# Two layers of a hybrid attention, retention, SSD and gated feed-forward block

A Trainium2 kernel in raw Bass, and a series of changes to it. Each change is traced through the code, then its result is given.

The kernel keeps 512 latent and 128 context tokens in `x` and runs `layer_loop` for two trips, each of which starts with an all-engine barrier that clears every semaphore. The sync queue streams weight slabs into the two `raw` buffers; the scalar engine rounds each one after the `load_ada` slabs into `w_hi` and the vector engine puts the remainder into `w_lo`, so that `three` can form each product from three matmuls. The tensor engine works through eight PSUM banks, which the scalar and vector engines empty, while gpsimd does elementwise work such as `rope`. Within a layer counting semaphores order the work between engines: `hi_ready`, `lo_ready`, `gate_done`, `up_done`, `back_done`, `act_ready` and `res_added` rise once per slab or half, and waits inside device loops add a multiple of the loop index to their threshold. `back_done`, `up_done` and `res_added` start each layer at `START`, and waits on them carry the same term.

## The inputs

The reference program's inputs, by name, type and shape:

~~~text
x_prompt: float32 [1, 128, 1024]
x_sample: float32 [1, 512, 1024]
cache_gqa_k: float32 [1, 2, 128, 2, 64]
cache_gqa_v: float32 [1, 2, 128, 2, 64]
cache_swa_k: float32 [1, 2, 128, 2, 64]
cache_swa_v: float32 [1, 2, 128, 2, 64]
state_ret: float32 [1, 2, 2, 4, 64, 64]
state_ssd: float32 [1, 2, 2, 4, 64, 128]
c: float32 [1, 1024]
c_ctx: float32 [1024]
ada_w: float32 [2, 1024, 6144]
ada_b: float32 [2, 6144]
w_in: float32 [2, 1024, 3080]
ret_decay: float32 [2, 2, 4]
ret_gn_g: float32 [2, 256]
gqa_q_norm: float32 [2, 64]
gqa_k_norm: float32 [2, 64]
ssd_conv_w: float32 [2, 3, 768]
ssd_conv_b: float32 [2, 768]
ssd_dt_bias: float32 [2, 2, 4]
ssd_a_log: float32 [2, 2, 4]
ssd_d: float32 [2, 4]
ssd_norm_g: float32 [2, 256]
swa_sink: float32 [2, 4]
w_out: float32 [2, 1024, 1024]
ln1_g: float32 [2, 1024]
ln1_b: float32 [2, 1024]
w_ffn_in: float32 [2, 1024, 5632]
w_ffn_out: float32 [2, 2816, 1024]
ln2_g: float32 [2, 1024]
ln2_b: float32 [2, 1024]
~~~

## The kernel

This version passes the check below. Parts that the changes do not touch are left out, as marked.

~~~python
from contextlib import ExitStack
import numpy as np
import concourse.bass as bass
from concourse import mybir
F32 = mybir.dt.float32
F32R = mybir.dt.float32r
ACT = mybir.ActivationFunctionType
ALU = mybir.AluOpType
AX = mybir.AxisListType.X
DM, DEPTH, HD, P = 1024, 2, 64, 128
CTX, LAT = 128, 512
TOK = CTX + LAT
NT = TOK // P
LT = LAT // P
CT = LT
KD = DM // P
HALF = TOK // 2
GRID_W = 64
THETA = 10000.0
DFF = -(-(8 * DM) // (3 * 256)) * 256
NFF = DFF // P
IN_W = 3080
NMOD = 6 * DM // P
ALPHA = (2.0 * DEPTH) ** 0.25
SCALE = HD ** -0.5
NEG = -1.0e30
GRID = LAT + 3 * P
IN_SLABS = [("x", [(1792, 2048)], False), ("b", [(2048, 2304)], False), ("c", [(2304, 2560)], False),
# ... lines 29 to 31 left out
NIN = len(IN_SLABS)
FF_PARTS = [8, 8, 6]
NADA = NMOD // 2
RAW_COLS = KD * 264
GROUPS_BEFORE = [0]
for _, _, _tok in IN_SLABS:
    GROUPS_BEFORE.append(GROUPS_BEFORE[-1] + (NT if _tok else 4))
K_OUT = NIN
K_FF = [K_OUT + KD]
K_DN = []
# ... lines 42 to 44 left out
K_ALL = K_FF[-1]
CONSTS = [("ident", P), ("ones", P), ("upper", P), ("lower", P), ("supper", P), ("slower", P), ("before", P),
# ... lines 47 to 51 left out
CONST_COLS = _n
def constants():
    out = np.zeros((P, CONST_COLS), np.float32)
    def put(name, a):
        lo, hi = CONST_AT[name]
        out[:, lo:hi] = a
# ... lines 58 to 80 left out
def build(nc, x_prompt, x_sample, cache_gqa_k, cache_gqa_v, cache_swa_k, cache_swa_v, state_ret, state_ssd,
# ... lines 82 to 85 left out
    x_hold = nc.dram_tensor("x_hold", (P, NT * DM), F32, kind="Internal").ap()
# ... lines 87 to 89 left out
    def at(offset, name, cols, dt=F32, rows=P):
        assert name not in names and offset + cols * 4 <= room, (name, offset + cols * 4, room)
        names.add(name)
        return nc.alloc_sbuf_tensor_at(name, [rows, cols], dt, offset=offset)
    def fixed(name, cols, dt=F32, rows=P):
        nonlocal base
        t = at(base, name, cols, dt, rows)
        base += cols * 4 + 31 & ~31
        return t
# ... lines 99 to 124 left out
    def region(start):
        here = [arena + start]
        def put(name, cols, dt=F32, rows=P):
            t = at(here[0], name, cols, dt, rows)[:]
            here[0] += cols * 4 + 31 & ~31
            return t
        return put, here
# ... lines 132 to 138 left out
    PAD = TOK + 4
    CON = LAT + 2
# ... lines 141 to 204 left out
    NP = max(FF_PARTS)
# ... lines 206 to 218 left out
    def k_(name):
        lo, hi = CONST_AT[name]
        return cst[:, lo:hi]
    ident, ones, upper, lower = k_("ident"), k_("ones"), k_("upper"), k_("lower")
    ps = ctx.enter_context(nc.psum_tensor("ps", [P, 8 * 512], F32))[:]
    bank = [ps[:, 512 * b:512 * (b + 1)] for b in range(8)]
    sems = {}
    def sem(name):
        sems[name] = ctx.enter_context(nc.semaphore(name))
        return sems[name]
# ... lines 229 to 315 left out
    alo_ready = sem("alo_ready")
    out_sent = sem("out_sent")
    dve_step = sem("dve_step")
    act_step = sem("act_step")
    pool_step = sem("pool_step")
    y_sent = sem("y_sent")
    numbers = sorted(s.num for s in sems.values())
    assert numbers[-1] - numbers[0] == len(numbers) - 1
    with nc.Block() as block:
        @block.sync
        def _(sp):
            sp.dma_start(cst[:], consts).then_inc(start_in, 16)
            sp.dma_start(x[:, 0:LT, :], x_sample[0].rearrange("(t p) d -> p t d", p=P)).then_inc(start_in, 16)
            sp.dma_start(x[:, CT, :], x_prompt[0]).then_inc(start_in, 16)
            sp.wait_ge(start_in, 48)
    def slab(t, nk, cols):
        return t[:, 0:nk * cols].rearrange("p (k c) -> p k c", k=nk)
    START = 1
    PARAM_DMAS = 26
    SENDS = 5
    layer_loop = nc.Fori(0, DEPTH)
    l = layer_loop.__enter__()
    nc.all_engine_barrier(sems_to_clear=range(numbers[0], numbers[-1] + 1))
    with nc.Block() as block:
        @block.sync
        def _(sp):
            n_param = [0]
            def param(out, in_):
                sp.dma_start(out, in_).then_inc(params_in, 16)
                n_param[0] += 1
            def lrow(a):
                return a[bass.ds(l, 1), :]
            param(prow[0:8, :], c[0].rearrange("(k p) -> k p", p=P))
            param(prow[8:16, :], c_ctx.rearrange("(k p) -> k p", p=P))
            param(prow[16:64, :], ada_b.rearrange("l (k p) -> (l k) p", p=P)[bass.ds(l * NMOD, NMOD), :])
            param(prow[64:82, :], ssd_conv_w.rearrange("l k (m p) -> (l k m) p", p=P)[bass.ds(l * 18, 18), :])
            param(prow[82:88, :], ssd_conv_b.rearrange("l (m p) -> (l m) p", p=P)[bass.ds(l * 6, 6), :])
            ada_v = ada_w.rearrange("l (k p) c -> p (l k) c", p=P)
            def load(s, out, in_, owner, value, first=True):
                if value > 0 and first:
                    sp.wait_ge(owner, value)
                sp.dma_start(out, in_).then_inc(raw_in[s % 2], 16)
            def load_ada(s):
                load(s, slab(raw[s % 2], KD, 256), ada_v[:, bass.ds(l * KD, KD), s * 256:(s + 1) * 256],
                     ada_used, s - 1)
# ... lines 361 to 414 left out
            for part, nf in enumerate(FF_PARTS):
                with sp.Fori(0, (nf) // 2) as pair:
                    i = pair * 2
                    for b in range(2):
                        sp.wait_ge(lo_ready, i + (K_FF[part] + b - 1))
                        dst = raw[b][:, 0:KD * 2 * P].rearrange("p (k u c) -> p k u c", k=KD, u=2)
                        for u in range(2):
# ... lines 422 to 428 left out
                with sp.Fori(0, (KD) // 2) as pair:
                    m = pair * 2
                    for b in range(2):
                        sp.wait_ge(lo_ready, m + (K_DN[part] + b - 1))
                        sp.dma_start(slab(raw[b], nf, P),
                                     dn_v[:, bass.ds(l * NFF + first_ff, nf), bass.ds(m * P + b * P, P)]
                                     ).then_inc(raw_in[b], 16)
                first_ff += nf
        def raw_count(k):
            total = 16 * (NADA // 2)
            for q in range(k % 2, k + 1, 2):
                if q < NIN:
                    total += 16 * len(IN_SLABS[q][1])
                elif any(K_FF[i] <= q < K_DN[i] for i in range(len(FF_PARTS))):
                    total += 32
                else:
                    total += 16
            return total
        def slab_size(k):
            if k < NIN:
                return KD * sum(b - a for a, b in IN_SLABS[k][1])
            for i, nf in enumerate(FF_PARTS):
                if K_FF[i] <= k < K_DN[i]:
                    return KD * 2 * P
                if K_DN[i] <= k < K_FF[i + 1]:
                    return nf * P
            return KD * P
        def slab_read(eng, k):
            if k < NIN:
                return eng.wait_ge(in_done, GROUPS_BEFORE[k + 1])
            if k < K_FF[0]:
                return eng.wait_ge(back_done, 2 * (k - K_OUT + 1) + START)
            ff = 0
            for i, nf in enumerate(FF_PARTS):
                if k < K_DN[i]:
                    return eng.wait_ge(up_done, 2 * (ff + k - K_FF[i] + 1) + START)
                if k < K_FF[i + 1]:
                    return eng.wait_ge(back_done, 2 * ((i + 1) * KD + k - K_DN[i] + 1) + START)
                ff += nf
        def split_hi(eng, k, i=None, read=None, before=0):
            n, b = slab_size(k), k % 2
            if i is None:
                eng.wait_ge(raw_in[b], raw_count(k))
                if k >= 2:
                    slab_read(eng, k - 2)
            else:
                per_slab = raw_count(k + 2) - raw_count(k)
                eng.wait_ge(raw_in[b], i * (per_slab // 2) + raw_count(k))
                eng.wait_ge(read, i * 2 + before)
            eng.activation(w_hi[b][:, 0:n], raw[b][:, 0:n], ACT.Copy).then_inc(hi_ready, 1)
        def split_lo(eng, k, i=None):
            n, b = slab_size(k), k % 2
            eng.wait_ge(hi_ready, k + 1 if i is None else i + (k + 1))
            eng.tensor_tensor(w_lo[b][:, 0:n], raw[b][:, 0:n], w_hi[b][:, 0:n].bitcast(F32),
                              ALU.subtract).then_inc(lo_ready, 1)
        items = [(t, h) for t in range(NT) for h in range(4)]
        def keys_of(kind, t):
            if t == CT:
                return [(LAT, P, [CT])]
            if kind == "g":
                return [(0, LAT, [0, 1, 2, 3]), (TOK, P, [5])]
            a, b = max(t - 1, 0), min(t + 1, LT - 1)
            return [(a * P, (b + 1 - a) * P, list(range(a, b + 1))), (TOK, P, [5])]
        def key_count(kind, t):
            return sum(len(v) for _, _, v in keys_of(kind, t))
        has_b = [[key_count(kind, t) > 4 for t, h in items] for kind in "wg"]
        nb_before = [[sum(hb[:i]) for i in range(len(items) + 1)] for hb in has_b]
        NI = len(items)
        @block.tensor
        def _(pe):
            freed = {}
            def take(b, by, value):
                if b in freed:
                    pe.wait_ge(*freed[b])
                freed[b] = (by, value)
            pe.sem_inc(back_done, START)
            pe.sem_inc(up_done, START)
            pe.wait_ge(params_in, 16 * PARAM_DMAS)
            take(4, params_ready, 1)
            pe.transpose(bank[4][:, 0:88], prow[:], ident[0:88, 0:88]).then_inc(params_turned, 1)
            pe.wait_ge(cond_ready, 1)
            take(5, mod_ready, 1)
            for s in range(NADA):
# ... lines 512 to 519 left out
            def to_features(n, source):
                for k in range(KD):
                    i = n * KD + k
                    take(4 + k % 2, fm_mid, i + 1)
                    take(6 + k % 2, fm_mid, i + 1)
                    for t in range(LT):
                        pe.transpose(bank[4 + k % 2][:, t * P:(t + 1) * P], source(t, k), ident)
                    pe.transpose(bank[6 + k % 2][:, 0:P], source(CT, k), ident).then_inc(fm_turned, 1)
            def x_tile(t, k):
                return x[:, t, k * P:(k + 1) * P]
            to_features(0, x_tile)
            pe.wait_ge(h_ready, KD)
            def three(out, a_h, a_l, b_h, b_l, first, last):
                pe.matmul(out, a_h, b_h, start=first, stop=False)
                pe.matmul(out, a_h, b_l, start=False, stop=False)
                return pe.matmul(out, a_l, b_h, start=False, stop=last)
# ... lines 536 to 562 left out
            def project_all(ks):
                for k in ks:
                    project(k)
# ... lines 566 to 588 left out
            for r in range(2):
                pe.wait_ge(xw_ready, r + 1)
                pe.wait_ge(st_ready, 5)
                for t in ([0, 1, 2] if r == 0 else [3, 2, 1]):
                    n_upd += 1
# ... lines 594 to 606 left out
            for t in range(NT):
# ... lines 608 to 623 left out
                if t < CT:
                    if t == 0:
                        pe.wait_ge(st_ready, 6 + 8)
                    take(3, y_out, t + 1)
                    for r in range(2):
# ... lines 629 to 675 left out
                def turn(i):
                    t, h = items[i]
                    n, nk = kind * NI + i, key_count(name, t)
                    pe.wait_ge(probs_ready, n + 1)
                    take(4, pTa_ready, n + 1)
                    for z in range(nk):
                        if z == 4:
                            take(5, pTb_ready, nb_before[kind][i] + 1)
                        out = bank[4][:, z * P:(z + 1) * P] if z < 4 else bank[5][:, 0:P]
                        last = pe.transpose(out, probs[:, i % 2, z * P:(z + 1) * P], ident)
                    last.then_inc(pT_done, 1)
# ... lines 687 to 715 left out
            for h in range(4):
# ... lines 717 to 744 left out
                pe.matmul(bank[2][:, h * HD:(h + 1) * HD], rctx[:, h, :],
                          r_v[:, CT, h * HD:(h + 1) * HD], start=True, stop=True).then_inc(ret_o, 1)
            pe.wait_ge(ret_kd, 2)
            take(7, ret_sto, 1)
# ... lines 749 to 758 left out
            def back_product(n, k0, nk, src_h, src_l):
                with pe.Fori(0, (KD) // 2) as pair:
                    i = pair * 2
                    for b in range(2):
                        wh, wl = slab(w_hi[b], nk, P), slab(w_lo[b], nk, P)
                        pe.wait_ge(lo_ready, i + (k0 + b + 1))
                        for half in range(2):
                            cols = slice(half * HALF, (half + 1) * HALF)
                            for q in range(nk):
                                last = three(bank[2 * b + half][:, 0:HALF], wh[:, q, :], wl[:, q, :],
                                             src_h[:, q, cols], src_l[:, q, cols], q == 0, q == nk - 1)
                            last.then_inc(back_done, 1)
                        pe.wait_ge(back_ready, i * 2 + 2 * (n * KD + b + 1))
                        pe.wait_ge(res_added, i + (n * KD + b + START))
                        for t in range(LT):
                            pe.transpose(bank[4][:, t * P:(t + 1) * P], back[:, b, t * P:(t + 1) * P], ident)
                        pe.transpose(bank[5][:, 0:P], back[:, b, LAT:TOK], ident).then_inc(back_turned, 1)
            back_product(0, K_OUT, KD, h_hi, h_lo)
            pe.wait_ge(ln_out, NT)
            to_features(2, x_tile)
            pe.wait_ge(h_ready, 3 * KD)
            first_ff = 0
            for part, nf in enumerate(FF_PARTS):
                k0 = K_FF[part]
                with pe.Fori(0, (nf) // 2) as pair:
                    i = pair * 2
                    for b in range(2):
                        wh = w_hi[b][:, 0:KD * 2 * P].rearrange("p (k u c) -> p k u c", k=KD, u=2)
                        wl = w_lo[b][:, 0:KD * 2 * P].rearrange("p (k u c) -> p k u c", k=KD, u=2)
                        pe.wait_ge(lo_ready, i + (k0 + b + 1))
                        f = first_ff + b
                        for u in range(2):
                            for half in range(2):
                                pe.wait_ge(silu_ready if u == 0 else act_ready, i * 2 + (2 * f + 1 + half))
                                for q in range(KD):
                                    cols = slice(half * HALF, (half + 1) * HALF)
                                    last = three(bank[2 * u + half][:, 0:HALF], wh[:, q, u, :], wl[:, q, u, :],
                                                 h_hi[:, q, cols], h_lo[:, q, cols], q == 0, q == KD - 1)
                                last.then_inc(gate_done if u == 0 else up_done, 1)
                first_ff += nf
                pe.wait_ge(alo_ready, first_ff)
                back_product(part + 1, K_DN[part], nf, a_hi, a_lo)
        @block.scalar
        def _(ac):
            def act(out, in_, func=ACT.Copy, **kw):
                return ac.activation(out, in_, func, **kw)
            def send(out, in_):
                ac.dma_start(out, in_).then_inc(out_sent, 16)
            ac.sem_inc(silu_ready, 2)
            ac.wait_ge(params_ready, 1)
            act(cond[:], pcol[:, 0:16], ACT.Silu).then_inc(cond_ready, 1)
            act(dec[:, 0, :], decay[:], ACT.Exp).then_inc(ret_a, 1)
            ac.wait_ge(ret_d, 1)
            act(dec[:, 2, :], dec[:, 1, :], ACT.Ln).then_inc(ret_a, 1)
            split_hi(ac, 0)
            def middle(n, shift, scale):
                for k in range(KD):
                    i, b = n * KD + k, k % 2
                    ac.wait_ge(fm_turned, i + 1)
                    if i >= 2:
                        ac.wait_ge(h_ready, i - 1)
                    if shift is None:
                        act(hmid[:, b, 0:LAT], bank[4 + b])
                        act(hmid[:, b, LAT:TOK], bank[6 + b][:, 0:P]).then_inc(fm_mid, 1)
# ... lines 823 to 887 left out
            ac.wait_ge(decays_dve, 1)
            for n, i in enumerate((10, 11, 12)):
                act(small[:, 13 + n, :], small[:, i, :], ACT.Exp).then_inc(decays_act, 1)
            for n in range(2 * NT):
                ac.wait_ge(seg_done, n + 1)
                if n >= 1:
                    ac.wait_ge(pr_ready, n)
                act(seg, bank[1 + n % 2], ACT.Exp).then_inc(seg_exp, 1)
                if n == 0:
                    ac.wait_ge(st_ready, 14)
                    ac.dma_start(new_ssd[0, bass.ds(l, 1)].rearrange("l r (g h) p n -> (l h p) r g n", g=2),
                                 sst_out.rearrange("p (r g n) -> p r g n", r=2, g=2)).then_inc(sst_sent, 16)
            ac.wait_ge(ssd_gated, 1)
            act(small[:, 17, 0:NT], small[:, 16, 0:NT], ACT.Ln).then_inc(rms_act, 1)
            ac.wait_ge(rms_act, 1)
            act(small[:, 18, 0:NT], small[:, 17, 0:NT], ACT.Exp, scale=-0.5).then_inc(rms_act, 1)
            ac.wait_ge(mix_ready, 1)
            for k in range(8, NIN):
                split_hi(ac, k + 1)
                leave(k)
            ac.wait_ge(g_rms, 1)
# ... lines 909 to 929 left out
                    if has_b[kind][i]:
                        n = kind * NI + i
                        ac.wait_ge(pT_done, n + 1)
                        if n >= 2:
                            ac.wait_ge(o_done, n - 1)
                        act(pT[:, i % 2, 4, :], bank[5][:, 0:P]).then_inc(pTb_ready, 1)
            for i, (new, src) in enumerate(((new_swa_k, w_qk[:, CT, 256:384]), (new_swa_v, w_v[:, CT, :]),
                                            (new_gqa_k, g_qk[:, CT, 256:384]), (new_gqa_v, g_v[:, CT, :]))):
                send(new[0, bass.ds(l, 1)].rearrange("l s h d -> s (l h d)"), src)
            ac.wait_ge(o_out, 2 * NT)
            for r in range(2):
                for j in range(2):
                    lg = 8 + 2 * r + j
                    if r == 0:
                        act(rqd[:, r, j, :], k_("row"), ACT.Exp, scale=dec[:, 3, lg:lg + 1]).then_inc(ret_a, 1)
# ... lines 945 to 948 left out
            act(kexp, kexp, ACT.Exp).then_inc(ret_a, 1)
            for h in range(4):
                ac.wait_ge(ret_d, 4 + h)
                act(toep, toep, ACT.Exp).then_inc(ret_a, 1)
            ac.wait_ge(ret_st, 1)
            act(rst_out[0:HD], bank[7][0:HD, :]).then_inc(ret_sto, 1)
            ac.wait_ge(ret_sto, 1)
            send(new_ret[0, bass.ds(l, 1)].rearrange("l r h d e -> d (l r h) e"),
                 rst_out[0:HD].rearrange("p (n e) -> p n e", n=8))
            ac.wait_ge(ret_d, 8)
            act(rstat[:, 2, :], rstat[:, 1, :], ACT.Ln).then_inc(ret_a, 1)
            ac.wait_ge(ret_a, 12)
            act(rstat[:, 3, :], rstat[:, 2, :], ACT.Exp, scale=-0.5).then_inc(ret_a, 1)
            ac.wait_ge(mix_ready, 4)
            middle(1, None, None)
            def come_back(n, k0, gate):
                def one(i, j, k):
                    if i is None:
                        if k + 1 < K_ALL:
                            split_hi(ac, k + 1)
                    else:
                        split_hi(ac, k + 1, i, back_done, 2 * (n * KD + j) + START)
                    b = j % 2
                    tile = mod[:, gate + j, :] if i is None else mod[:, bass.ds(i + (gate + j), 1), :]
                    act(gates[:, b:b + 1, :] if i is not None else gates[:, b, :], tile).then_inc(gates_ready, 1)
                    ready = n * KD + j + 1
                    ac.wait_ge(gates_ready, ready if i is None else i + ready)
                    for half in range(2):
                        need = 2 * (n * KD + j) + half + 1
                        ac.wait_ge(back_done, need + START if i is None else i * 2 + (need + START))
                        src = bank[2 * b + half]
                        if half == 0:
                            last = act(back[:, b, 0:HALF], src[:, 0:HALF], ACT.Copy, scale=gates[:, b, 0:1])
                        else:
                            act(back[:, b, HALF:LAT], src[:, 0:LAT - HALF], ACT.Copy, scale=gates[:, b, 0:1])
                            last = act(back[:, b, LAT:TOK], src[:, LAT - HALF:HALF], ACT.Copy, scale=gates[:, b, 1:2])
                        last.then_inc(back_ready, 1)
                slab_read(ac, k0 - 1)
                with ac.Fori(0, (KD - 2) // 2) as pair:
                    i = pair * 2
                    for j in range(2):
                        one(i, j, k0 + j)
                for j in range(KD - 2, KD):
                    one(None, j, k0 + j)
            def layer_norm(n):
                ac.wait_ge(ln_d, 2 * n + 1)
                act(ln_r[:, 1, :], ln_r[:, 0, :], ACT.Ln).then_inc(ln_a, 1)
                ac.wait_ge(ln_a, 3 * n + 1)
                act(ln_r[:, 1, :], ln_r[:, 1, :], ACT.Exp, scale=-0.5).then_inc(ln_a, 1)
                ac.wait_ge(ln_d, 2 * n + 2)
                for t in range(NT):
                    last = act(x[:, t, :], x[:, t, :], ACT.Identity, scale=ln_r[:, 1, t:t + 1],
                               bias=ln_r[:, 2, t:t + 1])
                last.then_inc(ln_a, 1)
            come_back(0, K_OUT, 16)
            layer_norm(0)
            middle(2, 24, 32)
            first_ff = 0
            for part, nf in enumerate(FF_PARTS):
                def one(i, j, k):
                    if i is None:
                        split_hi(ac, k + 1)
                    else:
                        split_hi(ac, k + 1, i, up_done, 2 * (first_ff + j) + START)
                    f, b = first_ff + j, j % 2
                    def at_(v):
                        return v if i is None else i * 2 + v
                    for half in range(2):
                        cols = slice(half * HALF, (half + 1) * HALF)
                        ac.wait_ge(gate_done, at_(2 * f + half + 1))
                        act(sg[:, b, cols], bank[half][:, 0:HALF], ACT.Silu).then_inc(silu_ready, 1)
                slab_read(ac, K_FF[part] - 1)
                with ac.Fori(0, (nf - 2) // 2) as pair:
                    i = pair * 2
                    for j in range(2):
                        one(i, j, K_FF[part] + j)
                for j in range(nf - 2, nf):
                    one(None, j, K_FF[part] + j)
                first_ff += nf
                come_back(part + 1, K_DN[part], 40)
            layer_norm(1)
            ac.wait_ge(out_sent, 16 * SENDS)
            ac.wait_ge(sst_sent, 16)
        @block.vector
        def _(ve):
            steps = [0]
            def step(ins):
                steps[0] += 1
                ins.then_inc(dve_step, 1)
                ve.wait_ge(dve_step, steps[0])
            def tt(out, a, b, op=ALU.mult):
                return ve.tensor_tensor(out, a, b, op)
            def ts(out, a, s1, s2, op0, op1=ALU.bypass):
                return ve.tensor_scalar(out, a, s1, s2, op0, op1)
            def wide(ap, n):
                return ap.unsqueeze(len(ap.shape)).to_broadcast(list(ap.shape) + [n])
            ve.sem_inc(res_added, START)
            ve.sem_inc(act_ready, 2)
            ve.wait_ge(params_turned, 1)
            ve.tensor_copy(pcol[:], bank[4][:, 0:88]).then_inc(params_ready, 1)
            ve.wait_ge(ret_a, 1)
            ts(dec[:, 1, :], dec[:, 0, :], -1.0, 1.0, ALU.mult, ALU.add).then_inc(ret_d, 1)
            ve.wait_ge(ret_d, 1)
# ... lines 1052 to 1067 left out
            def split_h(n):
                for k in range(KD):
                    i, b = n * KD + k, k % 2
                    ve.wait_ge(fm_mid, i + 1)
                    step(ve.tensor_copy(h_hi[:, k, :], hmid[:, b, :]))
                    tt(h_lo[:, k, :], hmid[:, b, :], h_hi[:, k, :].bitcast(F32), ALU.subtract).then_inc(h_ready, 1)
# ... lines 1074 to 1108 left out
            for m in range(4):
                ve.wait_ge(ssd_turned, m + 1)
                ve.tensor_copy(xb[:, 0:LT, m * P:(m + 1) * P],
                               bank[4 + m].rearrange("p (t c) -> p t c", t=LT)).then_inc(st_ready, 1)
            ve.wait_ge(ssd_turned, 5)
            ve.tensor_copy(xb[:, CT, :], bank[4]).then_inc(st_ready, 1)
            ve.wait_ge(ssd_turned, 6)
            ve.tensor_copy(hst[:, 0, 0, :], bank[5][:, 0:256])
            ve.tensor_copy(hst[:, 1, 3, :], bank[5][:, 256:512]).then_inc(st_ready, 1)
            ve.wait_ge(st_ready, 6)
            ve.wait_ge(cum_done, 1)
            def eight(ap):
                return ap.rearrange("p (t r h) -> p t r h", t=NT, r=2)
# ... lines 1122 to 1126 left out
            def heads(ap):
                return ap.rearrange("p (h d) -> p h d", d=HD)
            n = 0
            for r in range(2):
                for t in ([0, 1, 2] if r == 0 else [3, 2, 1]):
# ... lines 1132 to 1135 left out
                    ve.wait_ge(upd_done, n)
                    tt(hst[:, r, to, :], hst[:, r, to, :], bank[4 + n % 2][:, 0:256], ALU.add).then_inc(st_ready, 1)
                    ve.wait_ge(st_ready, 6 + n)
                n += 1
                ve.wait_ge(upd_done, n)
                ve.tensor_copy(sst_out[:, r * 256:(r + 1) * 256], bank[6 + r][:, 0:256]).then_inc(st_ready, 1)
            for t in range(NT):
                ve.wait_ge(sc_done, t + 1)
# ... lines 1144 to 1156 left out
                if t == 0:
                    ve.wait_ge(sst_sent, 16)
                yb = bank[4 + t % 2][:, 0:256]
                if t < CT:
# ... lines 1161 to 1185 left out
            step(tt(flat, flat, wide(g_st[:, 2, :], HD)))
            tt(g_qk, g_qk, qk_gain[:].unsqueeze(1).to_broadcast([P, NT, 384])).then_inc(g_normed, 1)
            for kind in range(2):
                for j in range(3):
# ... lines 1190 to 1210 left out
                def finish(t):
                    ve.wait_ge(o_done, kind * NI + 4 * (t + 1))
                    if kind == 0:
                        ve.wait_ge(sink_exp, t + 1)
                        step(tt(rowsum[:, 1, t, :], rowsum[:, 1, t, :], rowsum[:, 3, t, :], ALU.add))
                    step(ve.reciprocal(rowsum[:, 1, t, :], rowsum[:, 1, t, :]))
                    tt(heads(mix[:, t, :]), heads(bank[6 + t % 2][:, 0:256]), wide(rowsum[:, 1, t, :], HD)
                       ).then_inc(o_out, 1)
# ... lines 1219 to 1227 left out
                    if i + 2 < NI:
                        neg_max(i + 2)
                    if i % 4 == 0 and i > 0:
                        finish(i // 4 - 1)
                finish(NT - 1)
            ve.wait_ge(o_out, 2 * NT)
            ve.wait_ge(out_sent, 64)
            tt(kexp, k_("kpos"), dec[:, 3, 0:8]).then_inc(ret_d, 1)
            ve.wait_ge(ret_a, 7)
            ve.wait_ge(ret_k, 1)
            for r in range(2):
                ve.scalar_tensor_tensor(heads(kd[:, r, :]), heads(bank[4][:, 0:256]), SCALE,
                                        wide(kexp[:, 4 * r:4 * r + 4], HD), ALU.mult, ALU.mult).then_inc(ret_kd, 1)
# ... lines 1241 to 1279 left out
            def add_back(n, k0, alpha):
                def one(i, j, k):
                    if i is not None or k + 1 < K_ALL:
                        split_lo(ve, k + 1, i)
                    need = n * KD + j + 1
                    ve.wait_ge(back_turned, need if i is None else i + need)
                    at_ = slice(j * P, (j + 1) * P) if i is None else bass.ds(i * P + j * P, P)
                    lat, con = x[:, 0:LT, at_], x[:, CT, at_]
                    ve.scalar_tensor_tensor(lat, lat, alpha, bank[4].rearrange("p (t c) -> p t c", t=LT),
                                            ALU.mult, ALU.add)
                    ve.scalar_tensor_tensor(con, con, alpha, bank[5][:, 0:P], ALU.mult, ALU.add).then_inc(res_added, 1)
                with ve.Fori(0, (KD - 2) // 2) as pair:
                    i = pair * 2
                    for j in range(2):
                        one(i, j, k0 + j)
                for j in range(KD - 2, KD):
                    one(None, j, k0 + j)
            def layer_norm(n, added):
                ve.wait_ge(res_added, added + START)
                for t in range(NT):
                    for half in range(2):
                        last = ve.bn_stats(ln_st[:, t, 6 * half:6 * half + 6], x[:, t, 512 * half:512 * (half + 1)])
                step(last)
                for t in range(NT):
                    last = ve.bn_aggr(ln_mv[:, t, :], ln_st[:, t, :])
                step(last)
                ts(ln_r[:, 0, :], ln_mv[:, :, 1], 1e-5, None, ALU.add).then_inc(ln_d, 1)
                ve.wait_ge(ln_a, 3 * n + 2)
                ve.scalar_tensor_tensor(ln_r[:, 2, :], ln_mv[:, :, 0], -1.0, ln_r[:, 1, :], ALU.mult, ALU.mult
                                        ).then_inc(ln_d, 1)
                ve.wait_ge(ln_a, 3 * n + 3)
                ve.wait_ge(ln_in[n], 32)
                for t in range(NT):
                    last = tt(x[:, t, :], x[:, t, :], ln_gb[:, 0, :])
                step(last)
                for t in range(NT):
                    tt(x[:, t, :], x[:, t, :], ln_gb[:, 1, :], ALU.add).then_inc(ln_out, 1)
            add_back(0, K_OUT, ALPHA)
            layer_norm(0, KD)
            split_h(2)
            ve.wait_ge(out_sent, 16 * SENDS)
            first_ff = 0
            for part, nf in enumerate(FF_PARTS):
                def one(i, j, k):
                    split_lo(ve, k + 1, i)
                    f, b = first_ff + j, j % 2
                    def at_(v):
                        return v if i is None else i * 2 + v
                    for half in range(2):
                        cols = slice(half * HALF, (half + 1) * HALF)
                        ve.wait_ge(silu_ready, at_(2 * f + half + 3))
                        ve.wait_ge(up_done, at_(2 * f + half + 1 + START))
                        tt(act_[:, b, cols], sg[:, b, cols], bank[2 + half][:, 0:HALF]).then_inc(act_ready, 1)
                    ve.wait_ge(act_ready, at_(2 * f + 4))
                    hi, lo = ((a[:, j, :] if i is None else a[:, bass.ds(i + j, 1), :].rearrange("p o t -> p (o t)"))
                              for a in (a_hi, a_lo))
                    ts(hi, act_[:, b, :], 1.0, None, ALU.mult).then_inc(ahi_ready, 1)
                    ve.wait_ge(ahi_ready, f + 1 if i is None else i + (f + 1))
                    tt(lo, act_[:, b, :], hi.bitcast(F32), ALU.subtract).then_inc(alo_ready, 1)
                with ve.Fori(0, (nf - 2) // 2) as pair:
                    i = pair * 2
                    for j in range(2):
                        one(i, j, K_FF[part] + j)
                for j in range(nf - 2, nf):
                    one(None, j, K_FF[part] + j)
                first_ff += nf
                add_back(part + 1, K_DN[part], ALPHA if part == 0 else 1.0)
            layer_norm(1, KD * (1 + len(FF_PARTS)))
            ve.wait_ge(ln_out, 2 * NT)
        @block.gpsimd
        def _(po):
            steps = [0]
            def step(ins):
                steps[0] += 1
                ins.then_inc(pool_step, 1)
                po.wait_ge(pool_step, steps[0])
            def tt(out, a, b, op=ALU.mult):
                return po.tensor_tensor(out, a, b, op)
            def wide(ap, n):
                return ap.unsqueeze(len(ap.shape)).to_broadcast(list(ap.shape) + [n])
            for a in (0, LAT + 1, LAT + 2, PAD - 1):
                last = po.memset(xbc_in[:, :, a:a + 1], 0.0)
            last.then_inc(pool_pads, 1)
            po.wait_ge(dt_ready, 1)
            po.wait_ge(conv_acc, 6)
            po.wait_ge(st_ready, 5)
            dt8 = small[:, 8, :].rearrange("p (t c) -> p t c", t=NT)
            x_part = xb[:, :, 0:256].rearrange("p t (h d) -> p t h d", d=HD)
            for r in range(2):
                tt(xdt[:, r].rearrange("p t (h d) -> p t h d", d=HD), x_part,
                   wide(dt8[:, :, 4 * r:4 * r + 4], HD)).then_inc(xdt_ready, 1)
            po.wait_ge(decays_act, 3)
            to_end = small[:, 15, :].rearrange("p (t c) -> p t c", t=NT)
            for r in range(2):
                po.wait_ge(xdt_ready, r + 1)
                if r:
                    po.wait_ge(upd_done, 4)
                tt(xw.rearrange("p t (h d) -> p t h d", d=HD), xdt[:, r].rearrange("p t (h d) -> p t h d", d=HD),
                   wide(to_end[:, :, 4 * r:4 * r + 4], HD)).then_inc(xw_ready, 1)
            n = 0
            for t in range(NT):
                for r, mask in ((0, k_("slower")), (1, k_("supper"))):
                    n += 1
                    if n > 2:
                        po.wait_ge(seg_done, n - 2)
                    tt(dam[:, r, :].rearrange("p (h q) -> p h q", h=4), mask.unsqueeze(1).to_broadcast([P, 4, P]),
                       wide(small[:, 0, t * 8 + r * 4:t * 8 + r * 4 + 4], P)).then_inc(dam_ready, 1)
            po.wait_ge(y_done, NT)
            tt(xdt[:, 0].rearrange("p t (h d) -> p t h d", d=HD), x_part,
               wide(skip_d[:].unsqueeze(1).to_broadcast([P, NT, 4]), HD)).then_inc(skip_ready, 1)
            def rope(kind, qk, out):
                for t in range(NT):
                    if t or kind:
                        po.wait_ge(roped, kind * NT + t)
                    q_in = qk[:, t, 0:256].rearrange("p (g j d) -> p g j d", g=2, j=2)
                    q_out = out[:, t, 0:256].rearrange("p (j g d) -> p g j d", g=2, j=2)
                    if t == CT:
                        po.tensor_copy(q_out, q_in)
                        po.tensor_copy(out[:, t, 256:384], qk[:, t, 256:384]).then_inc(roped, 1)
                        continue
                    cos = k_("cos")[:, t * HD:(t + 1) * HD]
                    sin = k_("sin")[:, t * HD:(t + 1) * HD].rearrange("p (f s d) -> p f s d", f=2, s=2)
                    xin = qk[:, t, :].rearrange("p (h f s d) -> p h f s d", h=6, f=2, s=2)
                    rot = rope_a.rearrange("p (h f s d) -> p h f s d", h=6, f=2, s=2)
                    for s in range(2):
                        tt(rot[:, :, :, s, :], xin[:, :, :, 1 - s, :],
                           sin[:, :, s, :].unsqueeze(1).to_broadcast([P, 6, 2, HD // 4]))
                    step(tt(rope_b.rearrange("p (h d) -> p h d", h=6), qk[:, t, :].rearrange("p (h d) -> p h d", h=6),
                            cos.unsqueeze(1).to_broadcast([P, 6, HD])))
                    ra = rope_a[:, 0:256].rearrange("p (g j d) -> p g j d", g=2, j=2)
                    rb = rope_b[:, 0:256].rearrange("p (g j d) -> p g j d", g=2, j=2)
                    tt(q_out, ra, rb, ALU.add)
                    tt(out[:, t, 256:384], rope_a[:, 256:384], rope_b[:, 256:384], ALU.add).then_inc(roped, 1)
            po.wait_ge(mix_ready, 1)
            po.wait_ge(in_out, GROUPS_BEFORE[8])
            rope(0, w_qk, qkr)
            po.wait_ge(g_normed, 1)
            po.wait_ge(qk_turned, 4)
            rope(1, g_qk, qkr)
            for n in range(4):
                po.wait_ge(ret_a, 3 + n)
                r, j = n // 2, n % 2
                tt(rqd[:, r, j, :], rqd[:, r, j, :], rqT[:, j, 0:LAT]).then_inc(ret_qd, 1)
    layer_loop.__exit__(None, None, None)
    nc.all_engine_barrier(sems_to_clear=range(numbers[0], numbers[-1] + 1))
    with nc.Block() as block:
        @block.sync
        def _(sp):
            sp.dma_start(y_sample[0].rearrange("(t p) d -> p t d", p=P), x[:, 0:LT, :]).then_inc(y_sent, 16)
            sp.dma_start(y_prompt[0], x[:, CT, :]).then_inc(y_sent, 16)
            sp.wait_ge(y_sent, 32)
    ctx.close()
_INS = ["x_prompt", "x_sample", "cache_gqa_k", "cache_gqa_v", "cache_swa_k", "cache_swa_v", "state_ret", "state_ssd",
# ... lines 1433 to 1435 left out
_OUTS = [(1, CTX, DM), (1, LAT, DM)] + [(1, DEPTH, CTX, 2, HD)] * 4 + [(1, DEPTH, 2, 4, HD, HD),
                                                                       (1, DEPTH, 2, 4, HD, P)]
def kernel(**inputs):
    import concourse.bacc as bacc
    from concourse.bass_utils import run_bass_kernel_spmd
    nc = bacc.Bacc("TRN2", target_bir_lowering=False, num_devices=1)
    arrays = {f"in_{name}": np.ascontiguousarray(inputs[name]) for name in _INS}
    arrays["in_consts"] = constants()
    args = [nc.dram_tensor(name, a.shape, F32, kind="ExternalInput").ap() for name, a in arrays.items()]
    args += [nc.dram_tensor(f"out_{i}", shape, F32, kind="ExternalOutput").ap() for i, shape in enumerate(_OUTS)]
    build(nc, *args)
    r = run_bass_kernel_spmd(nc, [arrays], core_ids=[0])
    return tuple(r.results[0][f"out_{i}"] for i in range(len(_OUTS)))
~~~

## The check

Each version is built for the chip and then run in the instruction-level simulator with its race detector on. The run must end, and the outputs must be finite and agree with the reference within bounds. A version can fail by a data race (a PSUM bank conflict among them), a semaphore race, a deadlock, NaN or inf, wrong values, a read of memory that it has not written, or a refusal by the build. The simulator fills memory that was never written with NaN and refuses most reads of bytes that still belong to an earlier tile.

## Change 1, to the kernel above

This one passes the check and is taken as given; a later change starts from it.

~~~diff
--- before.py
+++ after.py
@@ -330,7 +330,6 @@
             sp.wait_ge(start_in, 48)
     def slab(t, nk, cols):
         return t[:, 0:nk * cols].rearrange("p (k c) -> p k c", k=nk)
-    START = 1
     PARAM_DMAS = 26
     SENDS = 5
     layer_loop = nc.Fori(0, DEPTH)
@@ -457,13 +456,13 @@
             if k < NIN:
                 return eng.wait_ge(in_done, GROUPS_BEFORE[k + 1])
             if k < K_FF[0]:
-                return eng.wait_ge(back_done, 2 * (k - K_OUT + 1) + START)
+                return eng.wait_ge(back_done, 2 * (k - K_OUT + 1))
             ff = 0
             for i, nf in enumerate(FF_PARTS):
                 if k < K_DN[i]:
-                    return eng.wait_ge(up_done, 2 * (ff + k - K_FF[i] + 1) + START)
+                    return eng.wait_ge(up_done, 2 * (ff + k - K_FF[i] + 1))
                 if k < K_FF[i + 1]:
-                    return eng.wait_ge(back_done, 2 * ((i + 1) * KD + k - K_DN[i] + 1) + START)
+                    return eng.wait_ge(back_done, 2 * ((i + 1) * KD + k - K_DN[i] + 1))
                 ff += nf
         def split_hi(eng, k, i=None, read=None, before=0):
             n, b = slab_size(k), k % 2
@@ -501,8 +500,6 @@
                 if b in freed:
                     pe.wait_ge(*freed[b])
                 freed[b] = (by, value)
-            pe.sem_inc(back_done, START)
-            pe.sem_inc(up_done, START)
             pe.wait_ge(params_in, 16 * PARAM_DMAS)
             take(4, params_ready, 1)
             pe.transpose(bank[4][:, 0:88], prow[:], ident[0:88, 0:88]).then_inc(params_turned, 1)
@@ -769,7 +766,7 @@
                                              src_h[:, q, cols], src_l[:, q, cols], q == 0, q == nk - 1)
                             last.then_inc(back_done, 1)
                         pe.wait_ge(back_ready, i * 2 + 2 * (n * KD + b + 1))
-                        pe.wait_ge(res_added, i + (n * KD + b + START))
+                        pe.wait_ge(res_added, i + (n * KD + b))
                         for t in range(LT):
                             pe.transpose(bank[4][:, t * P:(t + 1) * P], back[:, b, t * P:(t + 1) * P], ident)
                         pe.transpose(bank[5][:, 0:P], back[:, b, LAT:TOK], ident).then_inc(back_turned, 1)
@@ -967,7 +964,7 @@
                         if k + 1 < K_ALL:
                             split_hi(ac, k + 1)
                     else:
-                        split_hi(ac, k + 1, i, back_done, 2 * (n * KD + j) + START)
+                        split_hi(ac, k + 1, i, back_done, 2 * (n * KD + j))
                     b = j % 2
                     tile = mod[:, gate + j, :] if i is None else mod[:, bass.ds(i + (gate + j), 1), :]
                     act(gates[:, b:b + 1, :] if i is not None else gates[:, b, :], tile).then_inc(gates_ready, 1)
@@ -975,7 +972,7 @@
                     ac.wait_ge(gates_ready, ready if i is None else i + ready)
                     for half in range(2):
                         need = 2 * (n * KD + j) + half + 1
-                        ac.wait_ge(back_done, need + START if i is None else i * 2 + (need + START))
+                        ac.wait_ge(back_done, need if i is None else i * 2 + need)
                         src = bank[2 * b + half]
                         if half == 0:
                             last = act(back[:, b, 0:HALF], src[:, 0:HALF], ACT.Copy, scale=gates[:, b, 0:1])
@@ -1009,7 +1006,7 @@
                     if i is None:
                         split_hi(ac, k + 1)
                     else:
-                        split_hi(ac, k + 1, i, up_done, 2 * (first_ff + j) + START)
+                        split_hi(ac, k + 1, i, up_done, 2 * (first_ff + j))
                     f, b = first_ff + j, j % 2
                     def at_(v):
                         return v if i is None else i * 2 + v
@@ -1042,7 +1039,6 @@
                 return ve.tensor_scalar(out, a, s1, s2, op0, op1)
             def wide(ap, n):
                 return ap.unsqueeze(len(ap.shape)).to_broadcast(list(ap.shape) + [n])
-            ve.sem_inc(res_added, START)
             ve.sem_inc(act_ready, 2)
             ve.wait_ge(params_turned, 1)
             ve.tensor_copy(pcol[:], bank[4][:, 0:88]).then_inc(params_ready, 1)
@@ -1231,7 +1227,6 @@
                         finish(i // 4 - 1)
                 finish(NT - 1)
             ve.wait_ge(o_out, 2 * NT)
-            ve.wait_ge(out_sent, 64)
             tt(kexp, k_("kpos"), dec[:, 3, 0:8]).then_inc(ret_d, 1)
             ve.wait_ge(ret_a, 7)
             ve.wait_ge(ret_k, 1)
@@ -1295,7 +1290,7 @@
                 for j in range(KD - 2, KD):
                     one(None, j, k0 + j)
             def layer_norm(n, added):
-                ve.wait_ge(res_added, added + START)
+                ve.wait_ge(res_added, added)
                 for t in range(NT):
                     for half in range(2):
                         last = ve.bn_stats(ln_st[:, t, 6 * half:6 * half + 6], x[:, t, 512 * half:512 * (half + 1)])
@@ -1328,7 +1323,7 @@
                     for half in range(2):
                         cols = slice(half * HALF, (half + 1) * HALF)
                         ve.wait_ge(silu_ready, at_(2 * f + half + 3))
-                        ve.wait_ge(up_done, at_(2 * f + half + 1 + START))
+                        ve.wait_ge(up_done, at_(2 * f + half + 1))
                         tt(act_[:, b, cols], sg[:, b, cols], bank[2 + half][:, 0:HALF]).then_inc(act_ready, 1)
                     ve.wait_ge(act_ready, at_(2 * f + 4))
                     hi, lo = ((a[:, j, :] if i is None else a[:, bass.ds(i + j, 1), :].rearrange("p o t -> p (o t)"))
@@ -1348,7 +1343,7 @@
             ve.wait_ge(ln_out, 2 * NT)
         @block.gpsimd
         def _(po):
-            steps = [0]
+            steps, sent = [0], [0]
             def step(ins):
                 steps[0] += 1
                 ins.then_inc(pool_step, 1)
~~~

## Change 2, on top of change 1

~~~diff
--- before.py
+++ after.py
@@ -799,8 +799,6 @@
         def _(ac):
             def act(out, in_, func=ACT.Copy, **kw):
                 return ac.activation(out, in_, func, **kw)
-            def send(out, in_):
-                ac.dma_start(out, in_).then_inc(out_sent, 16)
             ac.sem_inc(silu_ready, 2)
             ac.wait_ge(params_ready, 1)
             act(cond[:], pcol[:, 0:16], ACT.Silu).then_inc(cond_ready, 1)
@@ -890,10 +888,6 @@
                 if n >= 1:
                     ac.wait_ge(pr_ready, n)
                 act(seg, bank[1 + n % 2], ACT.Exp).then_inc(seg_exp, 1)
-                if n == 0:
-                    ac.wait_ge(st_ready, 14)
-                    ac.dma_start(new_ssd[0, bass.ds(l, 1)].rearrange("l r (g h) p n -> (l h p) r g n", g=2),
-                                 sst_out.rearrange("p (r g n) -> p r g n", r=2, g=2)).then_inc(sst_sent, 16)
             ac.wait_ge(ssd_gated, 1)
             act(small[:, 17, 0:NT], small[:, 16, 0:NT], ACT.Ln).then_inc(rms_act, 1)
             ac.wait_ge(rms_act, 1)
@@ -930,9 +924,6 @@
                         if n >= 2:
                             ac.wait_ge(o_done, n - 1)
                         act(pT[:, i % 2, 4, :], bank[5][:, 0:P]).then_inc(pTb_ready, 1)
-            for i, (new, src) in enumerate(((new_swa_k, w_qk[:, CT, 256:384]), (new_swa_v, w_v[:, CT, :]),
-                                            (new_gqa_k, g_qk[:, CT, 256:384]), (new_gqa_v, g_v[:, CT, :]))):
-                send(new[0, bass.ds(l, 1)].rearrange("l s h d -> s (l h d)"), src)
             ac.wait_ge(o_out, 2 * NT)
             for r in range(2):
                 for j in range(2):
@@ -949,9 +940,6 @@
                 act(toep, toep, ACT.Exp).then_inc(ret_a, 1)
             ac.wait_ge(ret_st, 1)
             act(rst_out[0:HD], bank[7][0:HD, :]).then_inc(ret_sto, 1)
-            ac.wait_ge(ret_sto, 1)
-            send(new_ret[0, bass.ds(l, 1)].rearrange("l r h d e -> d (l r h) e"),
-                 rst_out[0:HD].rearrange("p (n e) -> p n e", n=8))
             ac.wait_ge(ret_d, 8)
             act(rstat[:, 2, :], rstat[:, 1, :], ACT.Ln).then_inc(ret_a, 1)
             ac.wait_ge(ret_a, 12)
@@ -1024,8 +1012,6 @@
                 first_ff += nf
                 come_back(part + 1, K_DN[part], 40)
             layer_norm(1)
-            ac.wait_ge(out_sent, 16 * SENDS)
-            ac.wait_ge(sst_sent, 16)
         @block.vector
         def _(ve):
             steps = [0]
@@ -1352,6 +1338,9 @@
                 return po.tensor_tensor(out, a, b, op)
             def wide(ap, n):
                 return ap.unsqueeze(len(ap.shape)).to_broadcast(list(ap.shape) + [n])
+            def send(out, in_):
+                sent[0] += 1
+                po.dma_start(out, in_).then_inc(out_sent, 16)
             for a in (0, LAT + 1, LAT + 2, PAD - 1):
                 last = po.memset(xbc_in[:, :, a:a + 1], 0.0)
             last.then_inc(pool_pads, 1)
@@ -1379,6 +1368,10 @@
                         po.wait_ge(seg_done, n - 2)
                     tt(dam[:, r, :].rearrange("p (h q) -> p h q", h=4), mask.unsqueeze(1).to_broadcast([P, 4, P]),
                        wide(small[:, 0, t * 8 + r * 4:t * 8 + r * 4 + 4], P)).then_inc(dam_ready, 1)
+                if t == 0:
+                    po.wait_ge(st_ready, 14)
+                    po.dma_start(new_ssd[0, bass.ds(l, 1)].rearrange("l r (g h) p n -> (l h p) r g n", g=2),
+                                 sst_out.rearrange("p (r g n) -> p r g n", r=2, g=2)).then_inc(sst_sent, 16)
             po.wait_ge(y_done, NT)
             tt(xdt[:, 0].rearrange("p t (h d) -> p t h d", d=HD), x_part,
                wide(skip_d[:].unsqueeze(1).to_broadcast([P, NT, 4]), HD)).then_inc(skip_ready, 1)
@@ -1408,13 +1401,23 @@
             po.wait_ge(mix_ready, 1)
             po.wait_ge(in_out, GROUPS_BEFORE[8])
             rope(0, w_qk, qkr)
+            send(new_swa_k[0, bass.ds(l, 1)].rearrange("l s h d -> s (l h d)"), w_qk[:, CT, 256:384])
+            send(new_swa_v[0, bass.ds(l, 1)].rearrange("l s h d -> s (l h d)"), w_v[:, CT, :])
             po.wait_ge(g_normed, 1)
+            send(new_gqa_k[0, bass.ds(l, 1)].rearrange("l s h d -> s (l h d)"), g_qk[:, CT, 256:384])
+            send(new_gqa_v[0, bass.ds(l, 1)].rearrange("l s h d -> s (l h d)"), g_v[:, CT, :])
             po.wait_ge(qk_turned, 4)
             rope(1, g_qk, qkr)
             for n in range(4):
                 po.wait_ge(ret_a, 3 + n)
                 r, j = n // 2, n % 2
                 tt(rqd[:, r, j, :], rqd[:, r, j, :], rqT[:, j, 0:LAT]).then_inc(ret_qd, 1)
+            po.wait_ge(ret_sto, 1)
+            send(new_ret[0, bass.ds(l, 1)].rearrange("l r h d e -> d (l r h) e"),
+                 rst_out[0:HD].rearrange("p (n e) -> p n e", n=8))
+            assert sent[0] == SENDS
+            po.wait_ge(out_sent, 16 * SENDS)
+            po.wait_ge(sst_sent, 16)
     layer_loop.__exit__(None, None, None)
     nc.all_engine_barrier(sems_to_clear=range(numbers[0], numbers[-1] + 1))
     with nc.Block() as block:
~~~

The change moves all output DMAs of the layer loop, with their closing waits on `out_sent` and `sst_sent`, from the scalar queue to the gpsimd queue, issuing them at new points. Two things are to be checked: whether each source, such as `w_v` or `g_v`, is complete when its `send` issues, and whether no engine overwrites a source, for instance from `kexp` onward, before its DMA has read it.

`po.wait_ge(st_ready, 14)` matches 6 + 8 increments, the last on the second copy into `sst_out`; `g_qk` goes out behind `g_normed` and `rst_out` behind `ret_sto`. Within one layer the vector engine keeps `ve.wait_ge(sst_sent, 16)`, and `ve.wait_ge(out_sent, 16 * SENDS)`, 80 for five sends, before it writes `a_hi` and `a_lo`. What decides is the life of the two semaphores across layers.

The Trainium skill's DMA page says that a DMA issued from GpSimd goes through the software descriptor generator. That generator keeps a running total of what it has queued on a semaphore, and Pool's drain waits for the total. The first layer queues one DMA on `sst_sent`: total 16, semaphore 16. The second trip's `nc.all_engine_barrier` then clears the semaphore through `sems_to_clear`, but not the total.

The second layer brings the total to 32 and the semaphore to 16, so Pool's drain after it is never satisfied. `out_sent` has the same fault, 160 against 80; the DMA on `sst_sent` is queued ahead of the five sends.

Verdict: it fails with a semaphore race.

Result: the version failed with a semaphore race.

~~~text
SemaphoreRace: Pool (I-7769) drains, which waits for semaphore $111 sst_sent to reach 32, the software DGE's count for the DMAs it queued on it, but the semaphore is at 16 after being decremented or cleared without a dma_reset: on hardware Pool is still waiting (dma_reset the semaphore before clearing it).
~~~

## Change 3, to the kernel above

This one passes the check and is taken as given; a later change starts from it.

~~~diff
--- before.py
+++ after.py
@@ -1348,7 +1348,7 @@
             ve.wait_ge(ln_out, 2 * NT)
         @block.gpsimd
         def _(po):
-            steps = [0]
+            steps, sent = [0], [0]
             def step(ins):
                 steps[0] += 1
                 ins.then_inc(pool_step, 1)
@@ -1357,6 +1357,9 @@
                 return po.tensor_tensor(out, a, b, op)
             def wide(ap, n):
                 return ap.unsqueeze(len(ap.shape)).to_broadcast(list(ap.shape) + [n])
+            def send(out, in_):
+                sent[0] += 1
+                po.dma_start(out, in_).then_inc(out_sent, 16)
             for a in (0, LAT + 1, LAT + 2, PAD - 1):
                 last = po.memset(xbc_in[:, :, a:a + 1], 0.0)
             last.then_inc(pool_pads, 1)
~~~

## Change 4, to the kernel above

~~~diff
--- before.py
+++ after.py
@@ -457,7 +457,7 @@
             if k < NIN:
                 return eng.wait_ge(in_done, GROUPS_BEFORE[k + 1])
             if k < K_FF[0]:
-                return eng.wait_ge(back_done, 2 * (k - K_OUT + 1) + START)
+                return eng.wait_ge(back_done, 2 * (k - K_OUT + 1))
             ff = 0
             for i, nf in enumerate(FF_PARTS):
                 if k < K_DN[i]:
~~~

The change drops `START` from the `back_done` value that `slab_read` waits for on the output-projection slabs, while the tensor engine still adds `START` to that semaphore. Two things are to be checked: whether both halves of slab `k - 2` are known finished before `split_hi` overwrites `w_hi[b]`, and whether `split_lo`, ordered through `hi_ready`, writes `w_lo[b]` only after those same matmuls.

The changed branch of `slab_read` serves `k` from `K_OUT` to `K_OUT + 7`. The scalar engine reaches it three times, after the three loop trips of `come_back(0, K_OUT, 16)`: in `split_hi` for slabs `K_OUT + 7` and `K_OUT + 8`, and in `slab_read(ac, K_FF[part] - 1)` for part 0. The thresholds are now 12, 14 and 16, while both halves of the slab concerned, with `START`, stand at 13, 15 and 17. Before each of them the same engine passed its `back_done` wait at `need + START` for the second half of output block 5, 6 or 7, and those waits ask for exactly 13, 15 and 17. Both halves are therefore finished before `w_hi[b]` is overwritten.

`split_lo` waits for `hi_ready` at `k + 1`. `split_hi` raises it once per slab, on the activation that writes `w_hi[b]`, which is issued after the waits just counted. The matmuls in `three` read `w_hi[b]` and `w_lo[b]` under the same `back_done` increments, so the write of `w_lo[b]` also follows them.

Verdict: it passes the check.

Result: the version passed the check.

## Change 5, on top of change 3

~~~diff
--- before.py
+++ after.py
@@ -1328,7 +1328,7 @@
                     for half in range(2):
                         cols = slice(half * HALF, (half + 1) * HALF)
                         ve.wait_ge(silu_ready, at_(2 * f + half + 3))
-                        ve.wait_ge(up_done, at_(2 * f + half + 1 + START))
+                        ve.wait_ge(up_done, at_(2 * f + half + 1))
                         tt(act_[:, b, cols], sg[:, b, cols], bank[2 + half][:, 0:HALF]).then_inc(act_ready, 1)
                     ve.wait_ge(act_ready, at_(2 * f + 4))
                     hi, lo = ((a[:, j, :] if i is None else a[:, bass.ds(i + j, 1), :].rearrange("p o t -> p (o t)"))
~~~

The change drops `START` from the vector engine's `up_done` wait before it multiplies `sg` by `bank[2 + half]`, leaving the tensor engine's initial increment of `up_done`. Two things are to be checked: whether the up matmuls of that `f` and `half` have finished when `bank[2 + half]` is read, and whether `act_ready` still tells the tensor engine truly that this bank may be overwritten.

`pe.sem_inc(up_done, START)` puts `up_done` at 1 before any matmul, and each finished up half adds one, so half `half` of `f` is done at 2f + half + 2. The vector engine now waits for 2f + half + 1, one group short. At `f` = 0, `half` = 0 that value is 1, true from the start of the layer. Of the two waits in front of the multiply, only `silu_ready` at 3 still holds it: the initial 2 plus the Silu of gate half 0. The multiply then reads `bank[2]` while the tensor engine goes on through gate half 1 to up half 0, which writes `bank[2 * u + half]`, bank 2.

Before that write the tensor engine waits for `act_ready` at 2f + 1 + half = 1, but `ve.sem_inc(act_ready, 2)` has already met it. Neither engine waits for the other on bank 2, across all 128 partitions. The Trainium skill's PSUM page says such a pair is not arbitrated and raises a collision error.

The multiply also takes what the output projection left in bank 2, a wrong value; outputs are compared only after the run, so the race is met first.

Verdict: it fails with a data race.

Result: the version failed with a data race.

~~~text
PsumBankConflict: PSUM bank conflict (core 0): PE WRITE(ps) and the earlier DVE READ(ps) both use PSUM bank 2, partitions 0-31, and nothing orders them: the earlier instruction is DVE instruction #428 and engine PE is only synchronized with DVE instructions through #426. Two engines may not access one 2048-byte PSUM bank within the same 32-partition quadrant at the same time, reads included and whether or not their bytes overlap (here partitions 0-127 on DVE and 0-127 on PE): the bank is one single-ported RAM per partition and the hardware does not arbitrate. On trn2 the NEFF runs to completion and NRT reports TRAINIUM_NC_ERROR_TYPE_PSUM_COLLISION (NRT_EXEC_COMPLETED_WITH_ERR, code 1004), a colliding read can return corrupted data and a colliding Activation or DVE write is mostly dropped; measured for every pairing of a PE write, an Activation read or write and a DVE read or write in one block, clean across quadrants and across banks. Order the two with a semaphore wait, or put them on different banks. (neuron-cc's scheduler fences such pairs, in a pass concourse does not run; Tile serializes the accesses to each PSUM bank.)
[cut]
~~~
